# A change to a kernel

A Trainium2 kernel in raw Bass. Each change is traced through the code before it is run; then its result is given, and at the end why.

## The inputs

From the reference program:

~~~python
D_MODEL = 2048
BATCH = 1
SEQ = 256
DEPTH = 1
DEC_BATCH = 1
DEC_SEQ = 32
PAST_LEN = 128
CHUNK = 64
D_CONV = 1024
CONV_WIDTH = 31
N_HEADS = 16
N_KV_HEADS = 4
HEAD_DIM = 64
GROUP = N_HEADS // N_KV_HEADS
D_ATTN = N_HEADS * HEAD_DIM
KV_DIM = N_KV_HEADS * HEAD_DIM
D_MIX = D_CONV + D_ATTN
IN_COLS = 2 * D_CONV + D_ATTN + 2 * KV_DIM
ROT_DIM = HEAD_DIM // 4
ROPE_THETA = 500000.0
WINDOW = 128
WINDOW_CHUNKS = WINDOW // CHUNK
N_MEM = 256
MEM_HEADS = 4
MEM_HEAD_DIM = 128
D_MEM = MEM_HEADS * MEM_HEAD_DIM
PEER_HEADS = 8
N_KEYS = 128
N_EXPERTS = N_KEYS * N_KEYS
PEER_DK = 256
PEER_TOPK = 16
PEER_BLOCK = 256
EPS = 1e-6
NEG = -1e30
kernel_name = "hymba_conformer_swa_peer_stream_step"
~~~

The reference program's inputs, by name, type and shape:

~~~text
x_prompt: float32 [1, 256, 2048]
x_sample: float32 [1, 32, 2048]
mem_prompt: float32 [1, 256, 2048]
cache_conv: float32 [1, 1, 30, 1024]
cache_swa_k: float32 [1, 1, 128, 4, 64]
cache_swa_v: float32 [1, 1, 128, 4, 64]
cache_mem_k: float32 [1, 1, 256, 4, 128]
cache_mem_v: float32 [1, 1, 256, 4, 128]
norm_mix_g: float32 [1, 2048]
w_in: float32 [1, 2048, 3584]
conv_dw_w: float32 [1, 31, 1024]
conv_dw_b: float32 [1, 1024]
conv_ln_g: float32 [1, 1024]
conv_ln_b: float32 [1, 1024]
swa_sinks: float32 [1, 16]
w_out: float32 [1, 2048, 2048]
norm_cross_g: float32 [1, 2048]
norm_mem_g: float32 [1, 2048]
w_cq: float32 [1, 2048, 512]
w_ck: float32 [1, 2048, 512]
w_cv: float32 [1, 2048, 512]
w_co: float32 [1, 512, 2048]
norm_ffn_g: float32 [1, 2048]
peer_wq: float32 [1, 2048, 2048]
peer_subkeys: float32 [1, 8, 2, 128, 128]
peer_u: float32 [1, 16384, 2048]
peer_v: float32 [1, 16384, 2048]
norm_final_g: float32 [2048]
~~~

## The kernel

This version passes the check below. Parts that the changes do not touch are left out, as marked.

~~~python
from contextlib import ExitStack, contextmanager
import concourse.bass as bass
import numpy as np
from concourse import mybir
F32 = mybir.dt.float32
F32R = mybir.dt.float32r
U32 = mybir.dt.uint32
ALU = mybir.AluOpType
ACT = mybir.ActivationFunctionType
AX = mybir.AxisListType
ds = bass.ds
P = 128
D = 2048
DT = D // P
NP_, NS = 256, 32
N = NP_ + NS
MEM = 256
CONV = 1024
CT = CONV // P
# ... lines 20 to 35 left out
GLU0, VKQ0, MEM0, OUT0, CQ0, CO0, PQ0, U0, V0 = 0, 16, 28, 36, 52, 56, 60, 76, 204
SLOTS = V0 + 128
RAW = 4
AHEAD = 2
# ... lines 40 to 92 left out
Q_GMIX, Q_GCROSS, Q_GMEM, Q_GFFN, Q_GFIN, Q_CW, Q_CB, Q_LG, Q_LB, Q_SINK = 0, 16, 32, 48, 64, 80, 328, 336, 344, 352
Q_W = 364
class Own:
    def __init__(self, eng, sem):
        self.eng, self.sem, self.n, self.it = eng, sem, 0, 0
    def done(self, ins, by=1):
        ins.then_inc(self.sem, by)
        self.n += by
    def wait(self, back=0):
# ... lines 102 to 105 left out
        self.it = (i - start) * per
        yield
        assert self.n - n0 == per, (self.n - n0, per)
        self.n, self.it = n0 + per * (end - start), 0
def swa_units():
    units = []
    for g in range(4):
        lo, t0 = HD * (g % 2), 4 * (g // 2)
        for c in range(4):
            k0, k1 = max(0, c - 2) * CHUNK, (c + 1) * CHUNK
            first = 0 if k0 == 0 else 2
            pieces = [(a, min(P, k1 - k0 - a), first + a // P) for a in range(0, k1 - k0, P)]
# ... lines 118 to 124 left out
def build(nc, dr):
    swa = swa_units()
    ctx = ExitStack()
    with ctx:
        def sb(where, name, shape, dt=F32):
            return where.enter_context(nc.sbuf_tensor(name, shape, dt))
        def sem(name):
            return ctx.enter_context(nc.semaphore(name))
        cst = sb(ctx, "cst", [P, C_W])
        par = sb(ctx, "par", [P, Q_W])
        negsink = sb(ctx, "negsink", [P, 12])
        eps = sb(ctx, "eps", [P, 1])
        hT = sb(ctx, "hT", [P, DT, N])
        with ExitStack() as o:
            gfb = sb(o, "gfb", [P, D])
            sb(o, "over_xh", [P, DT * N - D])
            yout = sb(o, "yout", [P, 2, D])
        xhl = sb(ctx, "xhl", [P, DT, 2, N], F32R)
        xh, xl = xhl[:, :, 0], xhl[:, :, 1]
        xu = xhl[:].rearrange("p d a n -> p d (a n)")
        xuh, xul = xu[:, :, 0:NU], xu[:, :, NU:2 * NU]
        with ExitStack() as o:
# ... lines 147 to 153 stand in the diff
        with ExitStack() as o:
            xs = sb(o, "xs", [P, DT, NS])
        sqsum = sb(ctx, "sqsum", [P, N])
        sqt = sb(ctx, "sqt", [P, N])
        eidx = sb(ctx, "eidx", [P, PICKS], U32)
        with ExitStack() as o:
            probS = sb(o, "probS", [P, 2, NS])
        gsp, hs, asp = sb(ctx, "gsp", [P, PICKS]), sb(ctx, "hs", [P, 2, PICKS]), sb(ctx, "asp", [P, PICKS])
        e = ExitStack()
        with e:
            mkvT = sb(e, "mkvT", [P, 8, MEM])
# ... lines 165 to 171 left out
            smkT = sb(e, "smkT", [P, MH, MEM])
            smv = sb(e, "smv", [P, 2, MH * P])
            with ExitStack() as o:
                bh, bl = sb(o, "bh", [P, DT, N], F32R), sb(o, "bl", [P, DT, N], F32R)
            with ExitStack() as o:
                kvT = sb(o, "kvT", [P, 4, N])
                qch = sb(o, "qch", [P, NP_ // CHUNK, 8, CHUNK])
                qsm = sb(o, "qsm", [P, 8, NS])
                glu = sb(o, "glu", [P, CT, XW])
                y = sb(o, "y", [P, CT, N])
                cacc = sb(o, "cacc", [P, 2, YW])
# ... lines 183 to 189 stand in the diff
                    small = sb(o1, "small", [P, 2, 12])
                    cprob = prob[:].rearrange("p a b -> p (a b)").rearrange("p (r c) -> p r c", r=2)
                    with ExitStack() as o2:
                        ckT = sb(o2, "ckT", [P, 2, WINDOW])
                        vtok = sb(o2, "vtok", [P, 6, 256])
                        zero = sb(o2, "zero", [P, 512])
                    with ExitStack() as o2:
                        qcT = sb(o2, "qcT", [P, MH, N])
# ... lines 198 to 251 left out
        acc = ctx.enter_context(nc.psum_tensor("acc", [P, 4, 512], F32))
        mis = ctx.enter_context(nc.psum_tensor("mis", [P, 4, 512], F32))
        ident, ones, iota = cst[:, C_ID:C_ID + P], cst[:, C_ONE:C_ONE + P], cst[:, C_IOTA:C_IOTA + P]
        rotm = cst[:, C_ROT:C_ROT + P]
        cos, sin = cst[:, C_COS:C_COS + N], cst[:, C_SIN:C_SIN + N]
        sinks = par[:, Q_SINK:Q_SINK + 12]
        banks = [[tile[:, c, :] for c in range(DC)] for tile in (acc, mis)]
        spare = hT[:].rearrange("p a n -> p (a n)")
        part3, sres = spare[0:NS, 0:D], spare[0:NS, D:2 * D]
        ssq, sroot, srstd, stmp = sqt[:, 0:16], sqt[:, 16:20], sqt[:, 20:24], sqt[:, 24:28]
        def bcast(ap, n, axis):
            return ap.unsqueeze(axis).broadcast_to(list(ap.shape[:axis]) + [n] + list(ap.shape[axis:]))
# ... lines 264 to 273 stand in the diff
        stat_done, root_done, rstd_done = sem("stat_done"), sem("root_done"), sem("rstd_done")
        pool_own, dve_own = sem("pool_own"), sem("dve_own")
        gate_done, sig_done, sgr_done = sem("gate_done"), sem("sig_done"), sem("sgr_done")
        hist_in, cache_in, conv_dve = sem("hist_in"), sem("cache_in"), sem("conv_dve")
        hist_zero, eps_ready, early_out, top_ready = sem("hist_zero"), sem("eps_ready"), sem("early_out"), sem("top_ready")
        vt_done, vt_out = sem("vt_done"), sem("vt_out")
        rot_done, rope_done = sem("rot_done"), sem("rope_done")
        ln_stat, ln_mean, ln_sq, ln_var, ln_root, ln_scaled, silu_done = (
# ... lines 282 to 327 left out
        def swa_result(un):
# ... lines 329 to 331 left out
            return xh[at], xl[at], src
        def sample_bank(h):
            return acc[:, h, :] if h < MH - 1 else mis[:, 1, :]
        def co_bank(m):
            return (acc, mis)[m // 4 % 2][:, m % 4, 0:N]
        SWA = dict(units=swa, sems=sw, scores=swa_scores, value=swa_value, result=swa_result, scale=HD ** -0.5)
        block = ctx.enter_context(nc.Block())
        @block.sync
        def _(sp):
            sp.dma_start(par[:], dr["par"]).then_inc(par_in, 16)
            for n in range(4):
                sp.dma_start(hT[:, 4 * n:4 * n + 4, :], dr["xT"][:, 4 * n:4 * n + 4, :]).then_inc(x_in[n], 16)
                if n == 0:
                    sp.dma_start(raw[:, 0], dr["w_mix"][0]).then_inc(raw_in[0], 16)
            sp.dma_start(raw[:, 1], dr["w_mix"][1]).then_inc(raw_in[1], 16)
            sp.dma_start(cst[:], dr["cst"]).then_inc(const_in, 16)
            for s in range(2, RAW):
                sp.dma_start(raw[:, s], dr["w_mix"][s]).then_inc(raw_in[s], 16)
            def stream(name, base, start, n_iters):
                with sp.Fori(start, n_iters) as i:
                    for s in range(4):
                        sp.wait_ge(slot_used, slot_no(base, i, s) - RAW + 1)
                        sp.dma_start(raw[:, s], dr[name][4 * i + s]).then_inc(raw_in[s], 16)
            stream("w_mix", GLU0, 1, 5)
            sp.wait_ge(slot_used, VKQ0)
            for n in range(4):
                sp.dma_start(memT[:, 4 * n:4 * n + 4, :], dr["memT"][:, 4 * n:4 * n + 4, :]).then_inc(mem_in[n], 16)
            stream("w_mix", GLU0, 5, 7)
            stream("w_mem", MEM0, 0, 1)
            sp.wait_ge(zeroed, 1)
            for b in range(NBLK):
                if b % 4 == 0:
                    sp.wait_ge(slot_used, MEM0 + b // 4 + 1)
                    s = b // 4
                    sp.dma_start(raw[:, s], dr["w_mem"][4 + s]).then_inc(raw_in[s], 16)
                sp.dma_start(dr["G"][b].rearrange("p j n -> p (j n)").rearrange("p (a c) -> p a c", a=4), bcast(zero[:], 4, 1)).then_inc(zero_out, 16)
            sp.dma_start(dr["ha"].rearrange("p j n -> p (j n)").rearrange("p (a c) -> p a c", a=8), bcast(zero[:], 8, 1)).then_inc(zero_out, 16)
            stream("w_out", OUT0, 0, 4)
# ... lines 370 to 380 left out
            for n in range(120, 128):
                sp.wait_ge(slot_used, U0 + n - RAW + 1)
                sp.dma_start(raw[:, n % 4], dr["u"][n]).then_inc(raw_in[n % 4], 16)
# ... lines 384 to 397 left out
            def v_iteration(i, last):
                for s in range(16):
                    b = 2 * i + s // 8
                    sp.wait_ge(slot_used, slot_no(V0, i, s, 16) - RAW + 1)
                    sp.dma_start(raw[:, s % 4], dr["v"][16 * i + s]).then_inc(raw_in[s % 4], 16)
                    if last and s >= 8:
# ... lines 404 to 414 left out
            with sp.Fori(0, NBLK // 2 - 1) as i:
                v_iteration(i, False)
            sp.wait_ge(slot_used, V0)
# ... lines 418 to 427 left out
        def _(act):
            def hi_next(base, i, s, stride=4):
                n = s + AHEAD
                act.wait_ge(raw_in[n % 4], 16 * (base // 4 + (stride // 4) * i + n // 4 + 1))
                act.activation(wh[:, n % 4], raw[:, n % 4], ACT.Copy).then_inc(hi_done, 1)
            def split(dst, src, gain):
                act.activation(dst, src, ACT.Copy, scale=gain).then_inc(split_hi, 1)
            def one(ap):
                return ap.rearrange("p a n -> p (a n)")
            def norm_root(n, src, which, count, cols=N):
# ... lines 438 to 440 left out
                act.activation(root[:, 0:cols], src[:, 0:cols], ACT.Sqrt, bias=eps[:, 0:1], scale=1.0 / D).then_inc(root_done, 1)
            act.wait_ge(par_in, 16)
            for t in range(DT):
                if t % 4 == 0:
                    act.wait_ge(x_in[t // 4], 16)
                if t == 4:
                    act.wait_ge(raw_in[0], 16)
                    act.activation(wh[:, 0], raw[:, 0], ACT.Copy).then_inc(hi_done, 1)
# ... lines 449 to 461 stand in the diff
                    if s % 2 == 0:
# ... lines 463 to 480 stand in the diff
                nt = tiles[1] - tiles[0]
                act.activation(vtok[0:ln, tiles[0]:tiles[1], :],
                               mis[0:ln, bank, 0:256 * nt].rearrange("p (t c) -> p t c", t=nt), ACT.Copy).then_inc(vt_out, 1)
            def attention(A, hooks):
                S, units, n = A["sems"], A["units"], len(A["units"])
                for k in range(n + 4):
                    if k in hooks:
                        hooks[k]()
                    if 0 <= k - 3 < n:
# ... lines 490 to 493 left out
                        R = un["rows"]
                        for m, (a, ln, _) in enumerate(un["pieces"]):
                            last = act.activation(probT[0:ln, 2 * m:2 * m + un["subs"], 0:R],
                                                  mis[0:ln, 2, 256 * m:256 * m + P * un["subs"]].rearrange("p (j r) -> p j r", r=P)[:, :, 0:R], ACT.Copy)
                        last.then_inc(S["turnout"], 1)
                    if 0 <= k - 4 < n:
                        act.wait_ge(S["value"], k - 3)
                        dh, _, src = A["result"](units[k - 4])
                        act.activation(dh, src, ACT.Copy).then_inc(S["valhi"], 1)
                    if k < n:
                        un, r = units[k], k % 2
                        R = un["rows"]
# ... lines 506 to 508 left out
                        for j in range(un["subs"]):
                            last = act.activation(prob[0:R, k % 3, 256 * j:256 * j + un["nk"]], mis[0:R, r, 256 * j:256 * j + un["nk"]], ACT.Exp,
                                                  bias=small[0:R, r, 2 + j:3 + j], scale=A["scale"], accum_out=small[0:R, r, 6 + j:7 + j])
                        if A is SWA:
                            last = act.activation(small[:, r, 8:8 + un["subs"]], small[:, r, 4:4 + un["subs"]], ACT.Exp)
                        last.then_inc(S["prob"], 1)
# ... lines 515 to 520 left out
            def ln_rootf():
                act.wait_ge(ln_var, 1)
                act.activation(root[:], acc[:, 1, 0:N], ACT.Sqrt, bias=eps[:, 0:1], scale=1.0 / CONV).then_inc(ln_root, 1)
            def conv_silu(t0, t1):
                act.wait_ge(ln_scaled, 1)
                for t in range(t0, t1):
                    act.activation(y[:, t, :], y[:, t, :], ACT.Silu, bias=par[:, Q_LB + t:Q_LB + t + 1],
                                   scale=par[:, Q_LG + t:Q_LG + t + 1]).then_inc(silu_done, 1)
            def conv_hi(t0, t1):
                for t in range(t0, t1):
                    act.wait_ge(silu_done, t + 1)
                    act.activation(xh[:, t, :], y[:, t, :], ACT.Copy).then_inc(split_hi, 1)
            def mem_root():
                norm_root(1, acc[:, 1], mem_stat, 1, MEM)
            def out_hi(n):
                hi_next(OUT0, 0, n - AHEAD)
            attention(SWA, {MEM_K0: mem_root, LN_K0 + 2: ln_squares, LN_K0 + 5: ln_rootf, **{k: lambda t=t: conv_silu(*t) for k, t in SILU_K.items()},
                            **{k: lambda t=t: conv_hi(*t) for k, t in CONV_HI_K.items()}, 20: lambda: out_hi(0), 21: lambda: out_hi(1)})
            for h in range(2):
                act.wait_ge(vt_done, 5 + h)
                act.activation(mvtok[:, :, 2 * P * h:2 * P * h + 2 * P], mis[:, h, :].rearrange("p (m c) -> p m c", m=2),
                               ACT.Copy).then_inc(vt_out, 1)
            act.wait_ge(split_lo, DT + CT)
            act.wait_ge(slot_used, OUT0)
            act.wait_ge(early_out, 16 * 7)
            with act.Fori(0, 4) as i:
                for s in range(4):
                    hi_next(OUT0, i, s)
                    act.wait_ge(acc_free, slot_no(OUT0, i, s) + 5)
                    split(one(bh[:, ds(4 * i + s, 1), :]), one(hT[:, ds(4 * i + s, 1), :]), par[:, ds(Q_GCROSS + 4 * i + s, 1)])
            def cross_exp(h):
# ... lines 552 to 555 left out
                for t, (rows, src) in enumerate(((P, mis[:, 0, 0:MEM]), (P, mis[:, 0, MEM:2 * MEM]), (NS, sample_bank(h)[0:NS, 0:MEM]))):
                    last = act.activation(cprob[0:rows, r, MEM * t:MEM * t + MEM], src, ACT.Exp, bias=small[0:rows, r, 3 + t:4 + t],
                                          scale=P ** -0.5, accum_out=small[0:rows, r, 6 + t:7 + t])
                last.then_inc(cr["prob"], 1)
            def cross_turnout(h):
# ... lines 561 to 563 left out
                act.activation(probT[:].rearrange("p a b -> p (a b)"), mis[:, 2, :], ACT.Copy)
                act.activation(probS[:].rearrange("p a b -> p (a b)"), sample_bank(h)[:, MEM:MEM + 2 * NS], ACT.Copy).then_inc(cr["turnout"], 1)
            def cross_hi(h):
                act.wait_ge(cr["value"], h + 1)
                act.activation(ch[:, h, :], mis[:, 3, 0:N], ACT.Copy).then_inc(cr["valhi"], 1)
            hi_next(CQ0, 0, 0)
            norm_root(2, mis[:, 3], stat_done, 1)
            hi_next(CQ0, 0, 1)
            cross_exp(0)
            hi_next(CQ0, 0, 2)
# ... lines 574 to 576 left out
            hi_next(CQ0, 0, 3)
# ... lines 578 to 580 left out
            hi_next(CO0, 0, 0)
# ... lines 582 to 584 left out
            hi_next(CO0, 0, 1)
            cross_turnout(3)
            cross_hi(3)
            for m in range(DT):
                act.wait_ge(co_free, m + 1)
                split(xh[:, m, :], hT[:, m, :], par[:, Q_GFFN + m:Q_GFFN + m + 1])
                if m in CO_NEXT:
                    hi_next(CO0, 0, CO_NEXT[m])
            def pq(i, first):
                for s in range(4):
                    hi_next(PQ0, i, s)
                    if first and s == 0:
# ... lines 597 to 607 left out
            def normal_hi():
                for j in range(DT):
                    if j % 4 == 0:
# ... lines 611 to 613 left out
                        else:
                            act.wait_ge(slot_used, U0)
                    split(xuh[:, j, :], xn[:, j, 0:NU], par[:, Q_GFFN + j:Q_GFFN + j + 1])
            def pq_scores(i, s):
# ... lines 618 to 620 left out
                act.activation(stok[:, h:2 * HEADS:HEADS, s % 2, :], mis[:, s % 2, 0:2 * P].rearrange("p (t c) -> p t c", t=2), ACT.Copy)
                act.activation(stok[rows, SAMPLE_UNIT + h // 4, s % 2, :], mis[rows, s % 2, 2 * P:3 * P], ACT.Copy).then_inc(pq_out, 1)
# ... lines 623 to 637 left out
            def u_iteration(it, gelu=True, hook=None):
                for s in range(4):
                    hi_next(U0, it, s)
# ... lines 641 to 648 left out
            def half_evac(q):
                act.wait_ge(slot_used, U0 + 2 * q + 2)
# ... lines 651 to 653 left out
                act.activation(hsum[:, q % 2], acc[:, c:c + 2, NU:2 * NU], ACT.Copy).then_inc(half_out, 1)
            act.sem_inc(gelu_done, 1)
            def row_evac(to, c, count):
                if c == 0:
                    act.wait_ge(xrow_turned, count)
                act.activation(to[:, 512 * c:512 * c + 512], mis[:, c, :], ACT.Copy).then_inc(xrow_out, 1)
            def hst_evac(s):
                if s == 0:
                    act.wait_ge(hst_turned, 1)
                act.activation(hst[0:NS, 512 * s:512 * s + 512], mis[0:NS, s, :], ACT.Copy).then_inc(hst_copied, 1)
            def four_times(count):
                act.wait_ge(xs_ready, count)
                act.activation(xs4[:], bcast(xs[:], P // NS, 2), ACT.Copy).then_inc(xs4_ready, 1)
# ... lines 667 to 695 left out
            def act_hi(b, r):
                act.wait_ge(prod_done, b + 1)
                act.activation(ah[:, r], gin[:], ACT.Copy).then_inc(ah_done, 1)
# ... lines 699 to 701 left out
            def v_iteration(i, last, hook=None):
                for s in range(16):
                    if not (last and s >= 16 - AHEAD):
                        hi_next(V0, i, s, 16)
                    if s % 8 == 4 and not (last and s > 8):
# ... lines 707 to 714 left out
            with act.Fori(0, V_GELU // 16) as i:
                v_iteration(i, False)
            v_iteration(V_GELU // 16, False, hook=pick_gelu)
            with act.Fori(V_GELU // 16 + 1, NBLK // 2 - 1) as i:
                v_iteration(i, False)
            v_iteration(NBLK // 2 - 1, True)
            def final_root(n, rows):
                act.activation(sroot[0:rows, n:n + 1], ssq[0:rows, 12 + n:13 + n], ACT.Sqrt, bias=eps[0:rows, 0:1],
                               scale=1.0 / D).then_inc(fin_root, 1)
            act.wait_ge(part_sum, 5)
            final_root(2, NS)
            act.wait_ge(slot_used, V0)
# ... lines 727 to 734 left out
        def _(dve):
            own = Own(dve, dve_own)
            def lo_next(base, i, s, stride=4):
                n = s + AHEAD
                dve.wait_ge(hi_done, slot_no(base, i, s, stride) + AHEAD + 1)
                dve.tensor_tensor(wl[:, n % 4], raw[:, n % 4], wh[:, n % 4].bitcast(F32), ALU.subtract).then_inc(lo_done, 1)
            def slot_ready(base, i, s, stride=4):
                dve.wait_ge(slot_used, slot_no(base, i, s, stride) + 1)
            def split(dst, src, gain, hi, count):
                dve.wait_ge(split_hi, count)
                dve.scalar_tensor_tensor(dst, src, gain, hi.bitcast(F32), ALU.mult, ALU.subtract).then_inc(split_lo, 1)
# ... lines 746 to 761 left out
            dve.sem_inc(acc_free, 4)
# ... lines 763 to 765 left out
            for t in range(DT):
                if t == 4:
                    dve.wait_ge(hi_done, 1)
                    dve.tensor_tensor(wl[:, 0], raw[:, 0], wh[:, 0].bitcast(F32), ALU.subtract).then_inc(lo_done, 1)
                split(xl[:, t, :], hT[:, t, :], par[:, Q_GMIX + t:Q_GMIX + t + 1], xh[:, t, :], t + 1)
            dve.wait_ge(hi_done, 2)
            dve.tensor_tensor(wl[:, 1], raw[:, 1], wh[:, 1].bitcast(F32), ALU.subtract).then_inc(lo_done, 1)
            def conv(ct, first, n0, n1):
                for n in range(n0, n1):
# ... lines 775 to 781 left out
                    w = par[:, ds(Q_CW + TAPS * ct + n, 1)]
                    if n >= 2:
                        own.wait(1)
                    elif not first:
                        dve.wait_ge(conv_dve, ct)
                    if n == 0:
                        own.done(dve.tensor_scalar(cacc[:, 0, :], x, w, par[:, ds(Q_CB + ct, 1)], ALU.mult, ALU.add))
# ... lines 789 to 792 left out
            def glu_iteration(i, with_conv, first=False, last=False):
                for s in range(4):
                    if not (last and s >= 4 - AHEAD):
                        lo_next(GLU0, i, s)
                    if first and s == 0:
                        norm_recip(0, mis[:, 2])
                    slot_ready(GLU0, i, s)
                    if s % 2 == 0:
                        if not (first and s == 0):
                            dve.wait_ge(sig_done, 2 * i + s // 2)
                        dve.tensor_tensor(gsb[:, 0, :], acc[:, s, 0:N], rstd[:, 1, :], ALU.mult).then_inc(gate_done, 1)
                        dve.wait_ge(gate_done, 2 * i + s // 2 + 1)
                        dve.sem_inc(acc_free, 1)
                    else:
                        dve.wait_ge(sgr_done, 2 * i + s // 2 + 1)
                        ct = 2 * i + s // 2
                        dve.tensor_tensor(one(glu[:, ds(ct, 1), HIST:HIST + NP_]), acc[:, s, 0:NP_], gsb[:, 2, 0:NP_], ALU.mult)
                        dve.tensor_tensor(one(glu[:, ds(ct, 1), HIST + S0:XW]), acc[:, s, NP_:N], gsb[:, 2, NP_:N], ALU.mult).then_inc(acc_free, 1)
                    if with_conv:
                        conv(i - 1, i == 1, 8 * s, 8 * s + 8)
            dve.wait_ge(const_in, 16)
            glu_iteration(0, False, first=True)
            dve.wait_ge(acc_free, GLU0 + 8)
            dve.wait_ge(hist_zero, 1)
            dve.wait_ge(hist_in, 16)
            glu_iteration(1, True)
            for i in (2, 3):
                dve.wait_ge(acc_free, GLU0 + 4 + 4 * i)
                glu_iteration(i, True, last=i == 3)
            dve.sem_inc(lo_done, OUT0 - VKQ0)
            dve.wait_ge(acc_free, VKQ0 + 4)
            def vkq(n):
                s = n % 4
                slot_ready(VKQ0, 0, n)
                if n < 4:
                    dve.tensor_tensor(kvT[:, s, :], acc[:, s, 0:N], rstd[:, 1, :], ALU.mult).then_inc(acc_free, 1)
                else:
                    for dst, src, r in q_parts(n - 4, acc[:, s, 0:N], rstd[:, 1, :]):
                        ins = dve.tensor_tensor(dst, src, r, ALU.mult)
                    ins.then_inc(acc_free, 1)
                steps = 32 * (CT - CONV_VKQ)
# ... lines 834 to 841 left out
            def rope(n):
                j = ROPE[n]
                bank = mis[:, n % 2, :] if n < ROPE_EARLY else acc[:, 0, :]
# ... lines 845 to 858 left out
            def attention(A, hooks):
                S, units, n = A["sems"], A["units"], len(A["units"])
                for k in range(n + 4):
                    if k in hooks:
                        hooks[k]()
                    if 0 <= k - 4 < n:
                        dve.wait_ge(S["valhi"], k - 3)
                        dh, dl, src = A["result"](units[k - 4])
                        dve.tensor_tensor(dl, src, dh.bitcast(F32), ALU.subtract).then_inc(S["vallo"], 1)
                    if k < n:
# ... lines 869 to 877 left out
                        if A is SWA:
                            c = un["sink"]
                            own.done(dve.scalar_tensor_tensor(small[:, r, 2:2 + m], small[:, r, 0:m], -A["scale"], negsink[:, c:c + m], ALU.mult, ALU.min))
                            own.wait(0)
                            dve.tensor_tensor(small[:, r, 4:4 + m], small[:, r, 2:2 + m], sinks[:, c:c + m], ALU.add).then_inc(S["negmax"], 1)
                        else:
                            dve.tensor_scalar(small[0:R, r, 2:2 + m], small[0:R, r, 0:m], -A["scale"], None, ALU.mult).then_inc(S["negmax"], 1)
                    if 0 <= k - 1 < n:
# ... lines 886 to 894 left out
                        for j in range(m):
                            p = prob[0:R, (k - 1) % 3, 256 * j:256 * j + un["nk"]]
                            last = dve.tensor_scalar(p, p, small[0:R, r, 10 + j:11 + j], None, ALU.mult)
                        last.then_inc(S["norm"], 1)
            def ln_center():
                dve.wait_ge(ln_stat, 1)
                dve.tensor_scalar(sqt[:], acc[:, 0, 0:N], 1.0 / CONV, None, ALU.mult).then_inc(ln_mean, 1)
                dve.wait_ge(ln_mean, 1)
                dve.tensor_tensor(y[:], y[:], bcast(sqt[:], CT, 1), ALU.subtract).then_inc(ln_mean, 1)
            def ln_scale():
# ... lines 905 to 908 left out
                dve.tensor_tensor(y[:], y[:], bcast(sqsum[:], CT, 1), ALU.mult).then_inc(ln_scaled, 1)
            def conv_lo(t0, t1):
                for t in range(t0, t1):
                    dve.wait_ge(split_hi, DT + t + 1)
                    dve.tensor_tensor(xl[:, t, :], y[:, t, :], xh[:, t, :].bitcast(F32), ALU.subtract).then_inc(split_lo, 1)
            dve.wait_ge(rope_done, ROPE_EARLY)
            def early(k):
                if k < 10 - ROPE_EARLY:
                    rope(ROPE_EARLY + k)
                if k == MEM_K0 + 1:
                    norm_recip(1, acc[:, 1], MEM)
# ... lines 920 to 924 left out
            def mem_evac(m):
                slot_ready(MEM0, 0, m)
                dve.tensor_tensor(mkvT[:, m, :], acc[:, 2 + m % 2, 0:MEM], rstd[:, 0, 0:MEM], ALU.mult).then_inc(acc_free, 1)
            def out_lo(n):
                lo_next(OUT0, 0, n - AHEAD)
# ... lines 930 to 932 left out
            with dve.Fori(0, 4) as i:
                for s in range(4):
                    lo_next(OUT0, i, s)
                    slot_ready(OUT0, i, s)
                    t = one(hT[:, ds(4 * i + s, 1), :])
                    dve.tensor_tensor(t, t, acc[:, s, 0:N], ALU.add).then_inc(acc_free, 1)
                    dve.wait_ge(acc_free, slot_no(OUT0, i, s) + 5)
                    split(one(bl[:, ds(4 * i + s, 1), :]), t, par[:, ds(Q_GCROSS + 4 * i + s, 1)],
                          one(bh[:, ds(4 * i + s, 1), :]), DT + CT + 4 * i + s + 1)
            def cross_query(h):
                slot_ready(CQ0, 0, h)
                dve.tensor_tensor(qcT[:, h, :], acc[:, h, 0:N], rstd[:, 0, :], ALU.mult).then_inc(acc_free, 1)
            def cross_max(h):
# ... lines 946 to 950 left out
                own.done(dve.tensor_reduce(small[0:NS, r, 2:3], sample_bank(h)[0:NS, 0:MEM], AX.X, ALU.max))
                own.wait(0)
                dve.tensor_scalar(small[:, r, 3:6], small[:, r, 0:3], -(P ** -0.5), None, ALU.mult).then_inc(cr["negmax"], 1)
            def cross_norm(h):
# ... lines 955 to 958 left out
                for t, rows in enumerate((P, P, NS)):
                    p = cprob[0:rows, r, MEM * t:MEM * t + MEM]
                    last = dve.tensor_scalar(p, p, small[0:rows, r, 9 + t:10 + t], None, ALU.mult)
                last.then_inc(cr["norm"], 1)
            def cross_lo(h):
                dve.wait_ge(cr["valhi"], h + 1)
                dve.tensor_tensor(cl[:, h, :], mis[:, 3, 0:N], ch[:, h, :].bitcast(F32), ALU.subtract).then_inc(cr["vallo"], 1)
            def co_sum(m):
# ... lines 967 to 970 left out
                dve.tensor_tensor(hT[:, m, :], hT[:, m, :], co_bank(m), ALU.add).then_inc(co_free, 1)
            def co_split(m):
                dve.wait_ge(co_free, m + 1)
                split(xl[:, m, :], hT[:, m, :], par[:, Q_GFFN + m:Q_GFFN + m + 1], xh[:, m, :], 2 * DT + CT + m + 1)
# ... lines 975 to 998 left out
            for m in range(DT):
                co_sum(m)
                if 8 <= m < 12:
                    dve.wait_ge(co_free, m + 1)
                    dve.sem_inc(acc_free, 1)
# ... lines 1004 to 1008 left out
            def pq(i, first):
                for s in range(4):
                    lo_next(PQ0, i, s)
                    if first and s == 0:
# ... lines 1013 to 1016 left out
                    if not (first and s < 2):
                        dve.wait_ge(pq_score, 4 * i + s - 1)
                    dve.tensor_tensor(qp[:, s % 2, :], acc[:, s, 0:N], rstd[:, 1, :], ALU.mult).then_inc(acc_free, 1)
                    first_heads(4 * i + s)
            def normal_lo():
                for j in range(DT):
                    split(xul[:, j, :], xn[:, j, 0:NU], par[:, Q_GFFN + j:Q_GFFN + j + 1], xuh[:, j, :], 3 * DT + CT + j + 1)
# ... lines 1024 to 1065 left out
            def u_evac(q):
# ... lines 1067 to 1071 left out
                dve.tensor_tensor(hbg[:, c:c + 2, :], acc[:, c:c + 2, 0:NU], hsum[:, q % 2], ALU.add).then_inc(acc_free, 2)
            def softmax_top(pair):
                two = slice(2 * pair, 2 * pair + 2)
                own.wait(0)
                dve.tensor_tensor(gij[:, 0, two, :], tv[:, two, :], bcast(tv[:, two, 0], K16, 2), ALU.subtract).then_inc(top_ready, 1)
# ... lines 1077 to 1115 left out
            def own_x():
                dve.tensor_tensor(xs[:], xn[:, :, NU:NP_], bcast(par[:, Q_GFFN:Q_GFFN + DT], NA, 2), ALU.mult).then_inc(xs_ready, 1)
            def sample_rows():
                dve.wait_ge(xrow_turned, 1)
                own.done(dve.tensor_tensor(xs[:], hT[:, :, NP_:N], bcast(par[:, Q_GFFN:Q_GFFN + DT], NS, 2), ALU.mult))
# ... lines 1121 to 1157 left out
            def u_extras(n):
# ... lines 1159 to 1164 left out
                if n in TOP:
                    softmax_top(TOP[n])
                    if TOP[n] == SAMPLE_PAIR:
                        own.wait(0)
                        dve.sem_inc(routed, 1)
# ... lines 1170 to 1187 left out
            def act_lo(b, r):
                dve.wait_ge(ah_done, b + 1)
                dve.tensor_tensor(al[:, r], gin[:], ah[:, r].bitcast(F32), ALU.subtract).then_inc(act_ready, 1)
# ... lines 1191 to 1227 left out
            def v_iteration(i, last):
                for s in range(16):
                    if not (last and s >= 16 - AHEAD):
                        lo_next(V0, i, s, 16)
                    if not (last and s > 8):
# ... lines 1233 to 1241 left out
                    if last and 6 <= s < 11:
# ... lines 1243 to 1266 left out
        def _(pe):
            def product(out, w, mh, ml, n, before=None, freed=None):
                wr, blocks = w
                for j in range(n):
# ... lines 1271 to 1273 left out
                    pe.matmul(out, wh[:, wr, b, :], mh(j), start=(j == 0), stop=False)
                    pe.matmul(out, wh[:, wr, b, :], ml(j), start=False, stop=False)
                    ins = pe.matmul(out, wl[:, wr, b, :], mh(j), start=False, stop=(j == n - 1))
# ... lines 1277 to 1279 left out
            def slot(base, i, s, mh, ml, cols=N, before=None, stride=4, freed=None):
# ... lines 1281 to 1283 left out
                product(acc[:, s % 4, 0:cols], (s % 4, lambda j: j), lambda j: mh[:, j, 0:cols], lambda j: ml[:, j, 0:cols],
                        DT, before, freed).then_inc(slot_used, 1)
            def u_slot(i, s, first=False):
# ... lines 1287 to 1289 left out
                for j in range(DT):
                    if first:
                        pe.wait_ge(split_lo, 3 * DT + CT + j + 1)
                    pe.matmul(acc[:, s, 0:2 * NU], wh[:, s, j, :], xu[:, j, 0:2 * NU], start=(j == 0), stop=False)
                    ins = pe.matmul(acc[:, s, 0:NU], wl[:, s, j, :], xuh[:, j, :], start=False, stop=(j == DT - 1))
                ins.then_inc(slot_used, 1)
# ... lines 1296 to 1300 left out
                        ins = pe.matmul(mis[:, bank, 0:cols], ones, sqb[:, n % 2, j, 0:cols], start=(c == 0 and j == 0), stop=(c == 7 and j == 1))
                    ins.then_inc(sq_used, 1)
            slot(GLU0, 0, 0, xh, xl, before=lambda j: pe.wait_ge(split_lo, j + 1))
            pe.wait_ge(const_in, 16)
            squares(0, 2, N)
            for s in range(1, 4):
                slot(GLU0, 0, s, xh, xl)
            with pe.Fori(1, 4) as i:
# ... lines 1309 to 1320 stand in the diff
            for n, (bank, starts, ln) in enumerate(((0, (0, P), P), (1, (CHUNK,), P), (2, (P + CHUNK,), CHUNK), (3, (NP_,), NS))):
                for a, k0 in enumerate(starts):
                    for j in range(2):
                        ins = pe.transpose(mis[0:ln, bank, 256 * a + P * j:256 * a + P * j + P], kvT[:, j, k0:k0 + ln], ident)
                ins.then_inc(vt_done, 1)
            def turn(n):
                j = ROPE[n]
                if n < 2:
# ... lines 1329 to 1333 left out
                bank = mis[:, n % 2, :] if n < ROPE_EARLY else acc[:, 0, :]
# ... lines 1335 to 1342 left out
            pe.wait_ge(mem_sq, 4)
            for m in range(DT):
                ins = pe.matmul(acc[:, 1, 0:MEM], ones, memsq[:, m, :], start=(m == 0), stop=(m == DT - 1))
# ... lines 1346 to 1348 left out
            def attention(A, hooks, fill):
                S, units, n = A["sems"], A["units"], len(A["units"])
                for k in range(n + 3):
# ... lines 1352 to 1361 left out
                    if 0 <= k - 2 < n:
                        un, r = units[k - 2], (k - 2) % 3
                        R = un["rows"]
# ... lines 1365 to 1383 left out
            def ln_sum():
                pe.wait_ge(rstd_done, 2)
                pe.wait_ge(ln_added, 1)
                pe.matmul(acc[:, 0, 0:N], ones, sqsum[:], start=True, stop=True).then_inc(ln_stat, 1)
            def ln_varf():
                pe.wait_ge(ln_added, 2)
                for j in range(2):
                    ins = pe.matmul(acc[:, 1, 0:N], ones, sqacc[:, j, :], start=(j == 0), stop=(j == 1))
                ins.then_inc(ln_var, 1)
            pe.wait_ge(rope_done, ROPE_EARLY)
            pe.wait_ge(vt_out, 4)
            pe.wait_ge(cache_in, 32)
            def mem_part(m, part):
                if part == 0:
                    pe.wait_ge(raw_in[m % 4], 16 * (MEM0 // 4 + m // 4 + 1))
                    pe.wait_ge(acc_free, MEM0 + m + 3)
# ... lines 1400 to 1406 stand in the diff
            for n in range(MEM_PARTS):
                fill.setdefault(MEM_K0 + mem_step(n), []).append(lambda n=n: mem_part(n // 4, n % 4))
            attention(SWA, {LN_K0 - 1: lambda: pe.wait_ge(rope_done, 10), LN_K0: ln_sum, LN_K0 + 4: ln_varf}, fill)
            pe.wait_ge(acc_free, OUT0 + 4)
            for h in range(2):
                for m in range(2):
                    for j in range(2):
                        ins = pe.transpose(mis[:, h, 256 * m + P * j:256 * m + P * j + P], mkvT[:, 4 + 2 * h + j, P * m:P * m + P], ident)
                ins.then_inc(vt_done, 1)
            pe.wait_ge(split_lo, DT + CT)
            pe.wait_ge(sw["vallo"], len(swa))
            with pe.Fori(0, 4) as i:
                for s in range(4):
                    slot(OUT0, i, s, xh, xl)
            def total(bank):
                pe.matmul(mis[:, bank, 0:N], ones, sqsum[:], start=True, stop=True).then_inc(stat_done, 1)
            def cross_scores(h):
# ... lines 1424 to 1429 left out
                for t in range(2):
                    pe.matmul(mis[:, 0, MEM * t:MEM * t + MEM], qcT[:, h, P * t:P * t + P], mkvT[:, h, :], start=True, stop=True)
                pe.matmul(sample_bank(h)[0:NS, 0:MEM], qcT[:, h, NP_:N], smkT[:, h, :], start=True, stop=True).then_inc(cr["score"], 1)
            def cross_turn(h):
# ... lines 1434 to 1437 left out
                for m in range(2):
                    for t in range(2):
                        pe.transpose(mis[:, 2, 256 * m + P * t:256 * m + P * t + P], cprob[:, r, MEM * t + P * m:MEM * t + P * m + P], ident)
                for m in range(2):
                    ins = pe.transpose(sample_bank(h)[:, MEM + NS * m:MEM + NS * m + NS], cprob[0:NS, r, 2 * MEM + P * m:2 * MEM + P * m + P],
# ... lines 1443 to 1455 left out
            def co_part(m, heads):
                for h in heads:
                    pe.wait_ge(cr["vallo"], h + 1)
                    w, out = (m // 4, 4 * (m % 4) + h), co_bank(m)
                    pe.matmul(out, wh[:, w[0], w[1], :], ch[:, h, :], start=(h == 0), stop=False)
                    pe.matmul(out, wh[:, w[0], w[1], :], cl[:, h, :], start=False, stop=False)
                    ins = pe.matmul(out, wl[:, w[0], w[1], :], ch[:, h, :], start=False, stop=(h == MH - 1))
                if heads[-1] == MH - 1:
                    ins.then_inc(co_done if m % 4 < 3 else slot_used, 1)
            def in_query0(j):
                pe.wait_ge(split_lo, DT + CT + j + 1)
# ... lines 1467 to 1514 left out
            def normed(j):
                pe.wait_ge(split_lo, 2 * DT + CT + j + 1)
            def pq(i, first):
                for s in range(4):
                    slot(PQ0, i, s, xh, xl, before=normed if first and s == 0 else None, freed=xn_free if i == 3 and s == 3 else None)
                    if first and s == 0:
# ... lines 1521 to 1523 left out
                    if s > 0:
                        scores(i, s - 1, first)
                if i < 3:
                    scores(i, 3, first)
            def scores(i, s, first):
                pe.wait_ge(acc_free, slot_no(PQ0, i, s) + 5)
                if not (first and s < 2):
# ... lines 1531 to 1551 left out
            with pe.Fori(1, XROW_IT) as i:
# ... lines 1553 to 1560 left out
            for c in range(DT):
                ins = pe.transpose(mis[0:NS, c // 4, P * (c % 4):P * (c % 4) + P], hT[:, c, NP_:N], ident)
            ins.then_inc(hst_turned, 1)
            with pe.Fori(HST_IT, 32) as i:
                for s in range(4):
                    u_slot(i, s)
            def residual():
                for d in range(DT):
                    for t in range(2):
                        ins = pe.matmul(banks[t][d // 4][:, P * (d % 4):P * (d % 4) + P], hT[:, d, P * t:P * t + P], ident, start=False, stop=False)
                ins.then_inc(res_turned, 1)
            pe.wait_ge(hst_copied, 4)
            def v_iteration(i, first=False, last=False):
                for s in range(16):
                    g = slot_no(V0, i, s, 16)
                    begin = first and s == 0
# ... lines 1577 to 1580 left out
                    end = last and s == 15
                    for t in (1, 0):
                        tok = slice(P * t, P * t + P)
                        for ap, w, stop in ((ah, wh, False), (al, wh, False), (ah, wl, end)):
                            for c in range(DC):
                                start = begin and ap is ah and w is wh
# ... lines 1587 to 1592 left out
                    ins.then_inc(pv_done if end else slot_used, 1)
                    if begin:
                        residual()
            v_iteration(0, first=True)
            with pe.Fori(1, NBLK // 2 - 1) as i:
                v_iteration(i)
            v_iteration(NBLK // 2 - 1, last=True)
        @block.gpsimd
        def _(pool):
# ... lines 1602 to 1606 left out
            for n in range(8):
# ... lines 1608 to 1611 left out
                src = hT[:, 2 * n:2 * n + 2, :]
                pool.tensor_tensor(sqb[:, n % 2], src, src, ALU.mult).then_inc(sq_done, 1)
            pool.dma_start(glu[:, :, S0:S0 + HIST], dr["cconv"]).then_inc(hist_in, 16)
            with pool.Fori(0, 4) as i:
                for s in range(2):
                    n = 2 * i + s
                    pool.wait_ge(sig_done, n + 1)
                    pool.wait_ge(acc_free, GLU0 + 4 + 2 * n)
# ... lines 1620 to 1636 stand in the diff
            pool.wait_ge(conv_dve, CT)
            own.wait(0)
            pool.tensor_tensor(sqsum[:], sqsum[:], y[:, CT - 1, :], ALU.add).then_inc(ln_added, 1)
            pool.wait_ge(rope_done, ROPE.index(1) + 1)
            pool.dma_start(dr["nkv_p"], kvT[:, 0:4, P:NP_]).then_inc(early_out, 16)
            pool.dma_start(dr["nkv_s"], kvT[:, 0:4, NP_:N]).then_inc(early_out, 16)
            pool.wait_ge(cache_in, 32)
            pool.dma_start(dr["nk_old"], ckT[:, :, NS:WINDOW]).then_inc(early_out, 16)
            pool.dma_start(dr["nv_old"], vtok[NS:WINDOW, 5, :]).then_inc(early_out, 16)
            for c in range(1, 4):
                pool.wait_ge(ln_sq, c + 1)
                if c == 1:
                    own.done(pool.tensor_tensor(sqacc[:], sqb[:, 0], sqb[:, 1], ALU.add))
                    own.wait(0)
                    pool.sem_inc(ln_used, 2)
# ... lines 1652 to 1655 left out
            pool.sem_inc(ln_added, 1)
# ... lines 1657 to 1659 left out
            pool.wait_ge(acc_free, OUT0 + 4)
# ... lines 1661 to 1663 left out
            with pool.Fori(0, 4) as i, own.loop(i, 0, 4, 8):
                for s in range(4):
                    t = one(hT[:, ds(4 * i + s, 1), :])
                    pool.wait_ge(acc_free, slot_no(OUT0, i, s) + 5)
# ... lines 1668 to 1672 left out
            pool.sem_inc(sq_done, 1)
            pool.wait_ge(stat_done, 1)
            own.done(pool.memset(sqsum[:], 0.0))
            pool.wait_ge(slot_used, CO0)
            pool.dma_start(skT[:], dr["skT"]).then_inc(sk_in, 16)
            for m in range(DT):
                pool.wait_ge(co_free, m + 1)
                own.wait(0)
                own.done(pool.tensor_tensor(sqt[:], hT[:, m, :], hT[:, m, :], ALU.mult))
# ... lines 1682 to 1684 left out
            pool.sem_inc(sq_done, 1)
            pool.wait_ge(slot_used, PQ0)
            pool.wait_ge(rstd_done, 4)
            for a in range(4):
                pool.tensor_tensor(xn[:, 4 * a:4 * a + 4, :], hT[:, 4 * a:4 * a + 4, 0:NP_], bcast(rstd[:, 1, 0:NP_], 4, 1), ALU.mult).then_inc(xn_ready, 1)
# ... lines 1690 to 1787 left out
def kernel(x_prompt, x_sample, mem_prompt, cache_conv, cache_swa_k, cache_swa_v, cache_mem_k, cache_mem_v,
# ... lines 1789 to 1804 left out
    glu = slots(a).reshape(2, CT, P, DT, P)[::-1].transpose(1, 0, 2, 3, 4).reshape(2 * CT, P, DT, P)
# ... lines 1806 to 1810 left out
    par = np.concatenate(
        [columns(norm_mix_g[0]), columns(norm_cross_g[0]), columns(norm_mem_g[0]), columns(norm_ffn_g[0]),
         columns(norm_final_g), conv_dw_w[0].reshape(TAPS, CT, P).transpose(2, 1, 0).reshape(P, CT * TAPS),
         columns(conv_dw_b[0]), columns(conv_ln_g[0]), columns(conv_ln_b[0]), sink_p, sink_s], axis=1)
    host = {
        "cst": constants(), "par": par,
        "xT": np.concatenate([tiles(x_prompt[0]), tiles(x_sample[0])], axis=2), "memT": tiles(mem_prompt[0]),
# ... lines 1818 to 1824 left out
        "cv": cache_swa_v[0, 0].reshape(WINDOW, 256), "smkT": tiles(cache_mem_k[0, 0].reshape(MEM, MH * P)),
        "smv": cache_mem_v[0, 0].reshape(2, P, MH * P).transpose(1, 0, 2),
        "skT": peer_subkeys[0].reshape(16, NKEYS, P).transpose(2, 0, 1)}
    outs = {"yp": (2, P, D), "ys": (NS, D), "mkvT": (P, 8, MEM), "nconv_p": (P, CT, HIST), "nconv_s": (P, CT, HIST),
# ... lines 1829 to 1847 left out
    kv, mem = (1, 1, WINDOW, 4, HD), (1, 1, MEM, MH, P)
# ... lines 1849 to 1851 left out
~~~

## The check

Each version is built for the chip and then run in the instruction-level simulator with its race detector on. The run must end, and the outputs must be finite and agree with the reference within bounds. A version can fail by a data race, a semaphore race, a deadlock, NaN or inf, wrong values, a read of memory that it has not written, or a refusal by the build. The simulator fills memory that was never written with NaN and refuses most reads of bytes that still belong to an earlier tile. The race detector takes semaphore waits and drains, with what follows from them, as order. Queue order serves between TensorE's matmuls and transposes, except in the row-tile case below; on another engine it does not order a compute instruction's write after an earlier compute instruction's read, whatever the distance. It also counts as data races, when nothing orders them, two engines on one PSUM bank and 32-partition quadrant, reads included; two matmuls from different row tiles of one tiling mode into one bank and quadrant; and two Pool instructions in which different Q7 cores both read or both write the same 16 partitions, the cores being counted from each operand's start partition. A wait on an engine's compute instruction covers its earlier compute instructions. Most reads of SBUF or PSUM bytes last written under another tensor's name are refused, padding included.

## Change 1, to the kernel above

~~~diff
--- before.py
+++ after.py
@@ -147,7 +147,7 @@
             raw = sb(o, "raw", [P, RAW, DT, P])
         wl = sb(ctx, "wl", [P, RAW, DT, P], F32R)
         with ExitStack() as o:
-            memsq, memT = sb(o, "memsq", [P, DT, MEM]), sb(o, "memT", [P, DT, MEM])
+            memsq, memg = sb(o, "memsq", [P, DT, MEM]), sb(o, "memg", [P, DT, MEM])
         wh = sb(ctx, "wh", [P, RAW, DT, P], F32R)
         root = sb(ctx, "root", [P, N])
         rstd = sb(ctx, "rstd", [P, 2, N])
@@ -183,7 +183,7 @@
             with ExitStack() as o:
                 sb(o, "over_B", [P, 2 * DT * N])
                 with ExitStack() as o1:
-                    xg = sb(o1, "xg", [P, DT, N])
+                    memT = sb(o1, "memT", [P, DT, MEM])
                 with ExitStack() as o1:
                     prob = sb(o1, "prob", [P, 3, 512])
                     probT = sb(o1, "probT", [P, 4, P])
@@ -264,10 +264,10 @@
         const_in, par_in = sem("const_in"), sem("par_in")
         mem_in = [sem(f"mem_in{n}") for n in range(4)]
         x_in = [sem(f"x_in{n}") for n in range(4)]
-        xg_ready = sem("xg_ready")
         mem_sq, mem_ready, mem_stat = sem("mem_sq"), sem("mem_ready"), sem("mem_stat")
         raw_in = [sem(f"raw_in{n}") for n in range(RAW)]
         hi_done, lo_done, slot_used = sem("hi_done"), sem("lo_done"), sem("slot_used")
+        vkq_lo = sem("vkq_lo")
         acc_free = sem("acc_free")
         split_hi, split_lo = sem("split_hi"), sem("split_lo")
         sq_done, sq_used = sem("sq_done"), sem("sq_used")
@@ -449,13 +449,9 @@
                 split(xh[:, t, :], hT[:, t, :], par[:, Q_GMIX + t:Q_GMIX + t + 1])
             act.wait_ge(raw_in[1], 16)
             act.activation(wh[:, 1], raw[:, 1], ACT.Copy).then_inc(hi_done, 1)
-            def glu_iteration(i, first=False, last=False):
+            def glu_iteration(i, first=False):
                 for s in range(4):
-                    if not (last and s >= 4 - AHEAD):
-                        hi_next(GLU0, i, s)
-                    if last:
-                        for t in range(4 * s, 4 * s + 4):
-                            act.activation(xg[:, t, :], hT[:, t, :], ACT.Copy, scale=par[:, Q_GMIX + t:Q_GMIX + t + 1]).then_inc(xg_ready, 1)
+                    hi_next(GLU0, i, s)
                     if first and s == 0:
                         act.wait_ge(eps_ready, 1)
                         norm_root(0, mis[:, 2], sq_used, 8)
@@ -463,18 +459,21 @@
                         act.wait_ge(gate_done, 2 * i + s // 2 + 1)
                         act.activation(gsb[:, 1, :], gsb[:, 0, :], ACT.Sigmoid).then_inc(sig_done, 1)
             glu_iteration(0, True)
-            with act.Fori(1, 3) as i:
+            with act.Fori(1, 4) as i:
                 glu_iteration(i)
-            glu_iteration(3, last=True)
             act.wait_ge(lo_done, VKQ0)
-            act.sem_inc(hi_done, OUT0 - VKQ0)
+            for n in range(12 - AHEAD):
+                hi_next(VKQ0, 0, n)
+            act.sem_inc(hi_done, OUT0 - MEM0)
+            act.wait_ge(slot_used, VKQ0 + 10)
             for n in range(4):
                 at = slice(4 * n, 4 * n + 4)
                 act.wait_ge(mem_in[n], 16)
                 act.activation(memsq[:, at, :], memT[:, at, :], ACT.Square).then_inc(mem_sq, 1)
-                act.wait_ge(mem_sq, n + 1)
+            for n in range(4):
+                act.wait_ge(slot_used, VKQ0 + 11 + n // 2)
                 for m in range(4 * n, 4 * n + 4):
-                    ins = act.activation(memT[:, m, :], memT[:, m, :], ACT.Copy, scale=par[:, Q_GMEM + m:Q_GMEM + m + 1])
+                    ins = act.activation(memg[:, m, :], memT[:, m, :], ACT.Copy, scale=par[:, Q_GMEM + m:Q_GMEM + m + 1])
                 ins.then_inc(mem_ready, 1)
             for n, (bank, ln, tiles) in enumerate(((0, P, (0, 2)), (1, P, (2, 3)), (2, CHUNK, (3, 4)), (3, NS, (4, 5)))):
                 act.wait_ge(vt_done, 1 + n)
@@ -1309,12 +1308,12 @@
                 for s in range(4):
                     slot(GLU0, i, s, xh, xl)
             for n in range(12):
-                pe.wait_ge(raw_in[n % 4], 16 * (VKQ0 // 4 + n // 4 + 1))
+                pe.wait_ge(vkq_lo, n + 1)
                 pe.wait_ge(acc_free, VKQ0 + n + 1)
                 for j in range(DT):
-                    if n == 0 and j % 4 == 0:
-                        pe.wait_ge(xg_ready, j + 4)
-                    ins = pe.matmul(acc[:, n % 4, 0:N], raw[:, n % 4, j, :], xg[:, j, :], start=(j == 0), stop=(j == DT - 1))
+                    pe.matmul(acc[:, n % 4, 0:N], wh[:, n % 4, j, :], xh[:, j, :], start=(j == 0), stop=False)
+                    pe.matmul(acc[:, n % 4, 0:N], wh[:, n % 4, j, :], xl[:, j, :], start=False, stop=False)
+                    ins = pe.matmul(acc[:, n % 4, 0:N], wl[:, n % 4, j, :], xh[:, j, :], start=False, stop=(j == DT - 1))
                 ins.then_inc(slot_used, 1)
             pe.wait_ge(rstd_done, 1)
             pe.wait_ge(acc_free, VKQ0 + 4 + 12)
@@ -1400,7 +1399,7 @@
                 for j in range(MEM_STEP * part, MEM_STEP * part + MEM_STEP):
                     if m == 0 and j % 4 == 0:
                         pe.wait_ge(mem_ready, j // 4 + 1)
-                    ins = pe.matmul(acc[:, 2 + m % 2, 0:MEM], raw[:, m % 4, j, :], memT[:, j, :], start=(j == 0), stop=(j == DT - 1))
+                    ins = pe.matmul(acc[:, 2 + m % 2, 0:MEM], raw[:, m % 4, j, :], memg[:, j, :], start=(j == 0), stop=(j == DT - 1))
                 if part == 3:
                     ins.then_inc(slot_used, 1)
             fill = {k: [lambda k=k: turn(ROPE_EARLY + k)] for k in range(10 - ROPE_EARLY)}
@@ -1620,17 +1619,29 @@
                     if s == 0:
                         pool.wait_ge(rstd_done, 1)
                     pool.tensor_tensor(gsb[:, 2, :], gsb[:, 1, :], rstd[:, 1, :], ALU.mult).then_inc(sgr_done, 1)
+            def weight_lo(n):
+                pool.wait_ge(hi_done, VKQ0 + n + 1)
+                pool.tensor_tensor(wl[:, n % 4], raw[:, n % 4], wh[:, n % 4].bitcast(F32), ALU.subtract).then_inc(vkq_lo, 1)
+            for n in range(AHEAD):
+                weight_lo(n)
             pool.wait_ge(acc_free, VKQ0 + 4)
             pool.wait_ge(hist_zero, 1)
             pool.wait_ge(hist_in, 16)
             pool.dma_start(dr["nconv_p"], glu[:, :, NP_:NP_ + HIST]).then_inc(early_out, 16)
             pool.dma_start(dr["nconv_s"], glu[:, :, XW - HIST:XW]).then_inc(early_out, 16)
-            for t in range(1, CT - 1):
+            def ln_part(t):
                 pool.wait_ge(conv_dve, t + 1)
                 if t > 1:
                     own.wait(0)
                 own.done(pool.tensor_tensor(sqsum[:], y[:, 0, :] if t == 1 else sqsum[:], y[:, t, :], ALU.add))
+            for n in range(AHEAD, 12):
+                weight_lo(n)
+                if n % 2 == 1:
+                    ln_part(n // 2)
+            for t in range(12 // 2, CT - 1):
+                ln_part(t)
             pool.wait_ge(slot_used, MEM0)
+            pool.wait_ge(mem_ready, 4)
             pool.dma_start(ckT[:], dr["ckT"]).then_inc(cache_in, 16)
             pool.dma_start(vtok[:, 5, :], dr["cv"]).then_inc(cache_in, 16)
             pool.memset(zero[:], 0.0).then_inc(zeroed, 1)
~~~

### Trace

**Step 1. The hunks in order.**
- `memT` leaves the region under `wh`; a new `memg` takes its place beside `memsq`.
- `xg` goes; `memT` [P,16,256] takes its offset, the one from which `prob`, `probT`, `small`, `ckT`, `vtok`, `zero` are also laid.
- `xg_ready` goes, `vkq_lo` comes.
- ACT: `glu_iteration` converts ahead always; the `xg` copies go; ten more `hi_next`; `sem_inc(hi_done, ...)` falls from 20 to 8; a `slot_used` wait; squares and gain copies become two loops, the second from `memT` to `memg`.
- PE: VKQ becomes three matmuls per j on `wh`, `wl`, `xh`, `xl`, waiting on `vkq_lo`.
- PE: `mem_part` reads `memg`.
- Pool: `weight_lo` writes `wl`; the LN sums are interleaved; `mem_ready` 4 is awaited before the cache loads.

**Step 2. Counts on `hi_done`.** Two initial conversions, 4×4 in the GLU loop: 18. Then `for n in range(12 - AHEAD)` adds 10: 28 = MEM0. `act.sem_inc(hi_done, OUT0 - MEM0)` adds 8: 36 = OUT0, the old total. `lo_done` stays at 16 + 20 = 36, as DVE still skips slots 16 and 17 and adds `OUT0 - VKQ0`. Both agree with the OUT stage.

**Step 3. May ACT overwrite `wh` for slot 16?** GLU i=3, s=2: n=4, `wh[:,0]`, wait `raw_in[0] >= 16*(0+3+1+1)` = 80, the fifth fill of slot 0. That DMA waited `slot_used >= 16-4+1` = 13, so PE had finished slot 12, and hence its `wl` reads. For slot 22 (n=6 in VKQ) the fill waited slot_used 19, so VKQ slot 18 is done. For slot 27 the fill waited 24. Every `wh` write follows the last PE read of that slot.

**Step 4. Pool's `wl` writes.** `weight_lo(n)` waits `hi_done >= 17+n`, reads `raw[n%4]` and `wh[n%4]`, writes `wl[n%4]`. Through the hi conversion it inherits slot_used 13+n, so PE has left that `wl` slot. PE's `vkq_lo >= n+1` covers the hi conversion too. The raw refill for slot 20 waits slot_used 17, after PE used `vkq_lo` 1, so Pool's raw read is finished. All operands are in SBUF, legal for GpSimd, and the dtypes are those DVE used for the same subtraction.

**Step 5. Can Pool's interleaving lock up?** `ln_part(1)` follows weight_lo(3) and needs conv_dve 2; t=2 after weight_lo(5) needs 3. DVE has three conv tiles from GLU iterations 1 to 3. t=3 after weight_lo(7) needs 4; by then PE can run VKQ 0 to 7 and DVE `vkq(7)`. The remaining tiles are spread over the vkq steps, `steps = 32 * (CT - CONV_VKQ)`; the spreading lines and CONV_VKQ are left out. An even spread of five tiles over twelve gives six tiles at that point. t=5 needs 6 with all twelve slots released. No cycle appears in the printed lines.

**Step 6. Is the `sem_inc` ordered after the last conversions?** In the old code `act.wait_ge(lo_done, VKQ0)` stood directly before it, and lo 16 implies hi 16 complete. Now hi conversions for slots 18 to 27 stand between. The Trainium skill's PSUM page says that a sequencer-only increment can fire while an earlier engine instruction is in flight. With hi 27 unfinished, hi_done could go 27 → 35 and release `weight_lo(11)`, which wants 28. All increments are ACT's, and whether this `sem_inc` counts as behind ACT's earlier ones is not settled by the printed lines. It is a possible semaphore race; it remains open.

**Step 7. `memsq` and `memg` over `wh`.** `wh` is 4 slots of 2048 floats; `memsq` is 4096 floats, slots 0 and 1; `memg` slots 2 and 3. Slots 0 and 1 are last used by VKQ 8 and 9, closed by `slot_used, VKQ0 + 10`. `memg` tiles 0 to 7 are slot 2, closed at VKQ0+11 (n=0,1); tiles 8 to 15 are slot 3, closed at VKQ0+12 (n=2,3). PE's `mem_part` waits `mem_ready` before reading `memg`, written under that name. Sound.

**Step 8. `memT` before its readers.** SP loads it after slot_used 16, ACT waits `mem_in[n]`. `over_B` reserves 2·16·288 = 9216 floats in front, the place of `bh`/`bl`, so `memT` shares no byte with those. The region's other tenants come later.

**Step 9. The later tenants of `memT`'s bytes.** From the common offset, in floats: `prob` 0–1536, `probT` 1536–2048, `small` 2048–2072, `ckT` 2072–2328, `vtok` 2328–3864, `zero` 3864–4376, apart from small padding. `memT` is 0–4096, tile m at 256m. So `vtok` tiles 0 and 1 (512 floats) lie in about 2328–2840, which is `memT` tiles 9 to 11; `vtok` tiles 2 to 4 lie in about 2840–3608, tiles 11 to 14.
- Pool's `ckT`, `vtok[:,5]` and `zero` wait `mem_ready` 4: ordered after the ACT reads.
- `prob` and `small` are reached only after PE's `vt_out` 4, an ACT increment behind the copies: ordered.
- `vtok` tiles 0 to 4 are written by ACT itself.

**Step 10. Is ACT's `vtok` write ordered after ACT's `memT` reads?** The reads: `act.activation(memg[:, m, :], memT[:, m, :], ...)`, n=2 for m=8..11, n=3 for m=12..15, incrementing `mem_ready`. The next lines are `act.wait_ge(vt_done, 1 + n)` and `act.activation(vtok[0:ln, tiles[0]:tiles[1], :], ...)`; the whole stretch is printed. Does `vt_done` carry `mem_ready`? PE reaches the transposes after VKQ, `rstd_done` 1 and `acc_free` 32, then transposes `kvT`. It looks at `mem_ready` only in `mem_part`, later. DVE's `acc_free` does not depend on it. ACT's own wait on slot_used 28 stands before the reads of m=8..15, so it cannot order them. ACT never waits on `mem_ready`.

For first trip n=0: write of `vtok` tiles 0,1 over `memT` tiles 9–11, whose read is one to seven instructions earlier on the same queue. On ACT the check does not take queue order as ordering a write after an earlier read, at any distance. The removed line `act.wait_ge(mem_sq, n + 1)` used to close just this kind of pair for the in-place gain. With `xg` in this place the readers were PE matmuls, which `vt_done` did cover. The pair is unordered: a data race.

**Step 11. The remaining places.** The VKQ matmuls: start at j=0 only, stop at the last `wl` product, bank n%4 in `acc` guarded by `acc_free`. `xh`, `xl` are next written inside the attention, after slot_used-derived waits. The values are the same product split in three, and `memg` carries the gain as the old in-place `memT` did, with `memsq` taken from unscaled data as before.

**Step 12. Weighing.** The ACT write of `vtok` over `memT` bytes that ACT's gain copies read has no ordering wait on any schedule. The unguarded `sem_inc` of step 6 comes earlier in the program but is only possible. The forecast is a data race on the bytes shared by `memT` and `vtok`, with a semaphore race on `hi_done` as the second candidate.

Verdict before the run: it fails with a data race (chance of passing: 9 in 100).

### Result

The version failed with a semaphore race.

~~~text
SemaphoreRace: Activation (I-788) increments semaphore 117:hi_done from 28 to 36 and is not ordered after Pool (I-11918)'s wait for it >= 25, which can be met by Activation (I-781) (incremented it to 25) and also by this update: on hardware the wait may pass after either.
~~~

## Trying a fix

Step 6 found it. Activation's I-788 is `act.sem_inc(hi_done, OUT0 - MEM0)`, 28 to 36; Pool's wait for 25 is `weight_lo(8)`, and I-781 is the conversion for slot 24. The repair owes a completion wait before the increment. Step 10 shows the same slip at `vtok` over `memT`, mended likewise.

~~~diff
--- before.py
+++ after.py
@@ -465,4 +465,5 @@
             for n in range(12 - AHEAD):
                 hi_next(VKQ0, 0, n)
+            act.wait_ge(hi_done, MEM0)
             act.sem_inc(hi_done, OUT0 - MEM0)
             act.wait_ge(slot_used, VKQ0 + 10)
@@ -476,4 +477,5 @@
                     ins = act.activation(memg[:, m, :], memT[:, m, :], ACT.Copy, scale=par[:, Q_GMEM + m:Q_GMEM + m + 1])
                 ins.then_inc(mem_ready, 1)
+            act.wait_ge(mem_ready, 4)
             for n, (bank, ln, tiles) in enumerate(((0, P, (0, 2)), (1, P, (2, 3)), (2, CHUNK, (3, 4)), (3, NS, (4, 5)))):
                 act.wait_ge(vt_done, 1 + n)
~~~

The 28 conversions alone bring `hi_done` to `MEM0`, so the increment to 36 now follows every increment that a `weight_lo` wait counts. `mem_ready` reaches 4 from the gain copies alone, so the `vtok` writes follow the `memT` reads. Both waits are met by earlier ACT instructions and change no total, so neither adds a cycle. What remains is a hazard in left-out lines, such as the placement of `conv_dve` or other tenants of the moved region. Chance of passing: 83 in 100.

The patched version passed the check.

The run confirms that both waits together pass, though not on a chip. The patch cures the race: the addition follows every conversion that Pool's waits count. The `mem_ready` wait was not tested alone, so the need for it is unproven. Activation gives up issuing the addition while conversions run, and the early start of the `vtok` copies. The addition could also stand after the gain loop, whose last `slot_used` wait is for `VKQ0 + 12`.

## Why change 1 failed

The check's rule decides: an increment that a wait does not count, but that can meet the wait in place of one that it counts, must be ordered after that wait or after the increments that it counts. The addition had neither from Pool's `weight_lo(8)` on.

The ordering stops exactly there. ACT's last conversion (28) needs the raw fill of slot 27, which waited `slot_used` >= 24. PE's 24th slot is VKQ n = 7, behind `vkq_lo` >= 8, which Pool raises after its wait for 24. Waits up to 24 therefore precede the `sem_inc`; those for 25 to 28 do not.

By the Trainium skill's PSUM page, a sequencer-only increment can fire while an earlier engine instruction is in flight. At 24 the added 8 gives 32, and Pool may subtract an unfinished `wh` slot from `raw`. A chip could thus be harmed (not run).

Before the change, `act.wait_ge(lo_done, VKQ0)` stood next to the addition, after the last conversion, and DVE's waits up to 16 had passed.

The trace in hindsight. Step 6 found the right line, then called the race "not settled by the printed lines" and left it open; step 12 ranked it below the `vtok` write as "only possible". That all increments are ACT's does not order the addition after the conversions. Following `raw_in` to `slot_used` 24 and `vkq_lo` 8 would have shown the first unordered wait, 25. Step 6 tried only the wait for 28. Step 4's statement that `vkq_lo` >= n+1 covers the hi conversion is false for n = 8 to 11, because the addition can meet those Pool waits in the conversion's place.

Step 10's second fault, ACT's `vtok` write over `memT` bytes that ACT's own copies read, is likely real by the check's stated rule, but no run shows it: the patched version closes it along with the first. Step 10 omitted the `ACT.Square` reads of `memT`, which the wait on the later `mem_ready` covers too. Its distance is also wrong: tiles 9 to 11 are read by the gain copies seven to five instructions before the first `vtok` write, not one to seven.

To carry over. When conversions are added in front of a bulk `sem_inc` on the same semaphore, check that the addition is ordered after the conversions' completion, or that every wait that they can meet has passed before it, by following the consumers' semaphores back to the incrementing engine.
